# A change to a kernel

A Trainium2 kernel in Tile. Each change is traced through the code before it is run; then its result is given, and at the end why.

## The inputs

From the reference program:

~~~python
D_MODEL = 1024
BATCH = 1
SEQ = 256
DEPTH = 2
HEAD_DIM = 64
A_HEADS = 8
A_KV_HEADS = 2
A_GROUP = A_HEADS // A_KV_HEADS
A_WINDOW = 128
A_BLOCK = 128
A_BAND_BLOCKS = 3
B_HEADS = 8
GRID_W = 64
B_MAX_ROWS = 8
B_WIN_C = 16
B_QBLOCK_C = 16
B_KBAND_C = 32
FFN_HIDDEN = -(-8 * D_MODEL // (3 * 256)) * 256
ROPE_THETA = 10000.0
EPS = 1e-6
NEG = -1e30
A_Q_W = A_HEADS * HEAD_DIM
A_KV_W = A_KV_HEADS * HEAD_DIM
B_W = B_HEADS * HEAD_DIM
IN_WIDTHS = [A_Q_W, A_KV_W, A_KV_W, B_W, B_W, B_W, D_MODEL, D_MODEL]
IN_COLS = sum(IN_WIDTHS)
IN_SPLITS = np.cumsum(IN_WIDTHS)[:-1].tolist()
N_HEADS_A = 8
HEAD_DIM_A = 64
D_A = N_HEADS_A * HEAD_DIM_A
ATTN_PATTERNS = ((128, 1), (512, 4), (2048, 16))
ATTN_BLOCK = 128
NUM_BUCKETS = 32
MAX_DISTANCE = 2048
N_HEADS_M = 4
HEAD_DIM_M = 128
D_M = N_HEADS_M * HEAD_DIM_M
CONV_K = 4
MLSTM_CHUNK = 128
P_IN = 3 * D_A + 2 * D_M
D_FF = 2816
N_EXPERTS = 8
TOP_K = 2
D_FF_E = 3584
N_DENSE = (DEPTH + 1) // 2
N_MOE = DEPTH // 2
def setup_inputs(seed=0):
    out = dict(first_inputs(seed))
    for name, value in second_inputs(seed + 1).items():
        if name != "x":
            out[name + "_2"] = value
    return out
def setup_inputs(seed=0):
    import zlib
    import numpy as np
    out = dict(_drawn_inputs(seed))
    spreads = {}
    factors = {'attn_norm_g': 7.415,
     'q_norm_a': 8.0,
     'k_norm_a': 8.0,
     'sink_a': 8.0,
     'q_norm_b': 8.0,
     'k_norm_b': 8.0,
     'rel_bias_b': 2.836,
     'rel_bias_2': 3.507,
     'b_gate_2': 8.0,
     'conv_b_2': 8.0,
     'm_norm_g_2': 25.453,
     'router_b_2': 8.0}
    for name, (base, spread) in spreads.items():
        noise = np.random.default_rng([zlib.crc32(name.encode()), seed]).standard_normal(out[name].shape)
        drawn = base * np.exp(spread * noise) if base else spread * noise
        out[name] = __import__('jax').numpy.asarray(drawn.astype(out[name].dtype))
    for name, factor in factors.items():
        out[name] = (out[name] * factor).astype(out[name].dtype)
    return out
~~~

## The kernel

This version passes the check below. Parts that the changes do not touch are left out, as marked.

~~~python
import contextlib
import math
import numpy as np
import concourse.bass as bass
import concourse.tile as tile
from concourse import mybir
F32 = mybir.dt.float32
F32R = mybir.dt.float32r
I32 = mybir.dt.int32
AF = mybir.ActivationFunctionType
ALU = mybir.AluOpType
AX = mybir.AxisListType
S, D, NL, FF, FE, NE = 256, 1024, 2, 2816, 3584, 8
NEG = -1e30
ALPHA = (2.0 * NL) ** 0.25
TWO_PI = 2.0 * math.pi
MAGIC = 12582912.0
_BUFS = {
    "raw": 4, "wh": 5, "wl": 5, "s2": 24, "bc": 2, "tiny": 40, "mm": 4, "ax": 4,
    "gqb": 2, "hg": 2, "ropeg": 4, "taps": 2, "wif": 2, "bif": 2, "stats": 2, "rms": 4,
}
_AHEAD = 3
_WAIT = {"g": 2, "h": 3, "y": 2, "a": 0, "q": 4, "k": 3, "b": 2, "s0": 1, "s1": 1, "s2": 2, "s3": 2, "o": 1, "mix": 3, "u": 3, "x": 2, "n0": 2, "n1": 1}
_WAIT.update({f"m{i}": 1 for i in range(15)})
_WAIT.update({"q": 5, "s3": 3, "n0": 3, "m0": 0, "m2": 2})
_PAIRS = 3
# ... lines 27 to 33 stand in the diff
def _constants():
    p = np.arange(128)
    cols = {}
    cols["ident"] = np.eye(128)
    cols["inv"] = np.tile((10000.0 ** (-np.arange(32, dtype=np.float64) / 32))[None, :], (128, 1))
    key = np.arange(S)[None, :]
    far = np.where(np.abs(key[:, :128] + 128 - p[:, None]) <= 128, 0.0, NEG)
    cols["mask"] = np.concatenate([far.T, np.zeros((128, 128)), far], axis=1)
    low = p[None, :] <= p[:, None]
    cols["cmask"] = np.where(low, 0.0, NEG)
    cols["cmaskT"] = np.where(low.T, 0.0, NEG)
    cols["upper"] = (p[:, None] <= p[None, :]).astype(float)
# ... lines 46 to 51 stand in the diff
        cols[k] = v.astype(np.float32)
        _COLS[k] = (at, at + v.shape[1])
        at += v.shape[1]
    return np.ascontiguousarray(np.concatenate(list(cols.values()), axis=1))
_CST = _constants()
def _multiplicity():
    p = np.arange(128)[:, None]
    dist = np.concatenate([p - np.arange(128)[None, :], p + 128 - np.arange(256)[None, :]], axis=1)
    c = (
        ((dist >= 0) & (dist <= 128)).astype(int)
# ... lines 62 to 64 left out
    return np.where(c > 0, np.log(np.maximum(c, 1)), NEG).astype(np.float32)
# ... lines 66 to 79 left out
class Weights:
    def __init__(self):
        self.pieces, self.parts = [], []
        self.size = {}
    def add(self, blocks, w, e):
        name = "wpre" if e is None else "wexp"
        per, sub = 2048 // w, 1024 // w
        for i in range(0, len(blocks), per):
            part = blocks[i : i + per]
            n = len(part)
            key = (name, e)
            at = self.size.get(key, 0)
            self.size[key] = at + 128 * n * w
            for j in range(0, n, sub):
                self.parts.append((len(self.pieces), j, min(sub, n - j)))
            self.pieces.append((name, e, at, n, w, part))
class Stream:
    def __init__(self, k, order, e=None):
        self.k, self.order, self.e = k, order, e
        self.used = self.split = self.loaded = self.over = 0
        self.raw, self.ready = {}, {}
        self.to_pool = 0
        self.done, self.held, self.lead = -1, True, _AHEAD
        self.slots, last, used = [], {}, {}
        ring, many = ["raw"] * _BUFS["raw"], {"raw": _BUFS["raw"], "s2": _GROUPS}
# ... lines 105 to 111 stand in the diff
            ring.append(a)
            used[a] = used.get(a, -1) + 1
            slot = a, used[a] % many.get(a, 1)
            self.slots.append((a, last.get(slot, -1)))
            last[slot] = i
    def room(self, a, n, w):
        k = self.k
        if a == "raw":
            return [k.tl(k.ring, "raw", [128, n, w])], n
        if a == "bc":
            return [k.row(1024).rearrange("p (n w) -> p n w", w=w) for _ in range(2)], 1024 // w
        if a == "s2":
            return [k.s2(1, 512) for _ in range(n)], 1
        at = 2048 * int(a)
        return [k.wide[:, at : at + n * w].rearrange("p (n w) -> p n w", w=w)], n
    def load(self, upto):
        k = self.k
        while self.loaded < len(self.order.pieces) and (self.loaded < upto or self.slots[self.loaded][1] <= self.done):
            if self.held and self.slots[self.loaded][0] == "bc":
                return
            name, e, at, n, w, _ = self.order.pieces[self.loaded]
            size = 128 * n * w
            a = self.slots[self.loaded][0]
            if name == "wpre":
                src = k.io[name][at : at + size].rearrange("(p n c) -> p n c", p=128, n=n)
            else:
                e = self.e if e < 0 else e
                src = k.io[name][bass.ds(e, 1), at : at + size].rearrange("o (p n c) -> (o p) n c", p=128, n=n)
            tiles, per = self.room(a, n, w)
            for i, raw in enumerate(tiles):
# ... lines 142 to 144 left out
    def ahead(self, upto):
        k = self.k
        nc = k.nc
        parts = self.order.parts
        while self.split < min(upto, len(parts)):
            p, j, m = parts[self.split]
# ... lines 151 to 153 left out
            wh = k.tl(k.ring, "wh", [128, m, w], F32R)
            wl = k.tl(k.ring, "wl", [128, m, w], F32R)
            engine = nc.gpsimd if self.to_pool > 0 or e is not None and self.split % _EVERY == 0 else nc.vector
            self.to_pool -= 1
            step = min(m, per)
            for i in range(0, m, step):
# ... lines 160 to 162 left out
                engine.tensor_tensor(l, raw, h.bitcast(F32), op=ALU.subtract)
            self.ready[self.split] = [(wh[:, i], wl[:, i]) for i in range(m)]
            self.split += 1
            if self.split == len(parts) or parts[self.split][0] != p:
# ... lines 167 to 176 left out
class Transposed:
    def __init__(self, k, make):
        self.k, self.make = k, make
        self.tiles = None
        self.gens, self.r, self.rh = {}, [None, None], [None, None]
    def parts(self):
        if self.tiles is None:
            k = self.k
            self.tiles = [k.tl(k.keep, tag, [128, 8, S], F32R) for tag in ("xTh", "xTl")]
        return self.tiles
    def feed(self, t, n):
        self.gens[t, n] = None
        self.gens[t, n] = self.k.go(self.make(t, n, self))
    def cut(self, t, n, src):
        hi, lo = (a[:, 4 * n : 4 * n + 4, 128 * t : 128 * t + 128] for a in self.parts())
        self.k.split_T(lambda i: src[:, 128 * i : 128 * i + 128], 4, hi, lo)
    def all(self):
        self.k.finish(*self.gens.values())
    def __call__(self, t, k):
        self.k.finish(self.gens[t, k // 4])
        hi, lo = self.parts()
        return hi[:, k, 128 * t : 128 * t + 128], lo[:, k, 128 * t : 128 * t + 128]
class Kernel:
    def __init__(self, tc, io, upto="all", orders=None):
        self.tc, self.nc, self.io = tc, tc.nc, io
        self.upto = upto
        self.dry = orders is None
        self.orders = [Weights(), Weights()] if orders is None else orders
# ... lines 205 to 209 left out
    def tl(self, pool, tag, shape, dt=F32):
        self.uid += 1
        if self.dry:
            return _Nothing()
        return pool.tile(list(shape), dt, tag=tag, name=f"{tag}_{self.uid}", bufs=_BUFS.get(tag, 1))
    def s2(self, *shape, dt=F32):
        return self.tl(self.work, "s2", [128, *shape], dt)
    def row(self, *shape):
        return self.tl(self.work, "bc", [128, *shape])
    def tiny(self, *shape):
        return self.tl(self.small, "tiny", [128, *shape])
    def ax(self, *shape):
        return self.tl(self.psum, "ax", [128, *shape])
    def mm(self, *shape):
        return self.tl(self.psum, "mm", [128, *shape])
    def c(self, name):
        a, b = _COLS[name]
        return self.cst[:, a:b]
    def bcast_row(self, dst, src, queue=None):
        (queue or self.nc.gpsimd).dma_start(dst, src.partition_broadcast(128))
    def go(self, gen):
        self.side.append(gen)
        self.step(gen)
        return gen
# ... lines 234 to 242 left out
    def wait(self, name):
        for _ in range(_WAIT[name]):
# ... lines 245 to 255 left out
    def parts(self, n, w=512):
        sub = 1024 // w
        for j in range(0, n, sub):
            m = min(sub, n - j)
            yield j, ([(_Nothing(), _Nothing())] * m if self.dry else self.stream.next())
# ... lines 261 to 263 left out
    def mac(self, out, x, w, first, last):
        nc = self.nc
        (xh, xl), (wh, wl) = x, w
        nc.tensor.matmul(out, xh, wh, start=first, stop=False)
        nc.tensor.matmul(out, xh, wl, start=False, stop=False)
        nc.tensor.matmul(out, xl, wh, start=False, stop=last)
    def project(self, lhs, nk, cols, done, k0=0, w=512, outer=0):
        self.begin([(128 * (k0 + k), cols) for k in range(nk)], w)
        sub = 1024 // w
        out = [None, None]
        def part(t, j, blocks):
            if out[t] is None:
                out[t] = self.mm(w)
            for i, b in enumerate(blocks):
# ... lines 278 to 284 left out
        gen = self.parts(nk, w)
        for _ in range(inner):
# ... lines 287 to 290 left out
        rest = list(gen)
        for t in range(2):
            for j, blocks in rest:
# ... lines 294 to 296 left out
    def project_T(self, xT, arr, l, c0, done):
        nc = self.nc
        self.begin([(128 * k, [(arr, (l,), c0, 512)]) for k in range(8)])
        out = [self.mm(2, S) for _ in range(2)]
        xT.all()
        hi, lo = xT.parts()
        for j, blocks in self.parts(8):
            for c in range(4):
                o = out[c // 2][:, c % 2]
                z = slice(128 * c, 128 * c + 128)
                for i, (wh, wl) in enumerate(blocks):
                    k = j + i
                    kw = dict(skip_group_check=True)
# ... lines 310 to 324 left out
    def rstd(self, ss, shape, scale, eps):
        nc = self.nc
        r = self.tiny(*shape)
        nc.gpsimd.tensor_scalar(r, ss, scale, eps, op0=ALU.mult, op1=ALU.add)
        mh = self.mhalf
        nc.gpsimd.tensor_tensor(r, r, mh.to_broadcast([128, *shape]), op=ALU.pow)
        return r
    def split_T(self, src, n, hi, lo, scale=None):
        nc = self.nc
        ps = self.ax(n, 128)
        for i in range(n):
            nc.tensor.transpose(ps[:, i], src(i), self.c("ident"))
        if scale is None:
            nc.scalar.copy(hi, ps)
            nc.vector.tensor_tensor(lo, ps, hi.bitcast(F32), op=ALU.subtract)
        else:
            nc.scalar.activation(hi, ps, AF.Copy, scale=scale)
            nc.vector.scalar_tensor_tensor(lo, ps, scale, hi.bitcast(F32), op0=ALU.mult, op1=ALU.subtract)
    def to_T(self, src, n, dst):
        nc = self.nc
        ps = self.ax(n, 128)
# ... lines 346 to 352 left out
    def scaled(self, g):
        ss = [self.tiny(2) for _ in range(2)]
        def f(t, n, xT):
# ... lines 356 to 359 left out
            junk = self.wide[:, 5648:5904].bitcast(mybir.dt.bfloat16)
            nc.scalar.activation(junk, self.x[t][:, z], AF.Square, accum_out=ss[t][:, n : n + 1])
            if n:
                s = ss[t]
                r = self.tl(self.small, "rms", [128, 2])
                nc.gpsimd.tensor_tensor(s[:, 0:1], s[:, 0:1], s[:, 1:2], op=ALU.add)
                nc.gpsimd.tensor_scalar(s[:, 0:1], s[:, 0:1], 1.0 / D, 1e-6, op0=ALU.mult, op1=ALU.add)
                nc.gpsimd.tensor_tensor(r[:, 0:1], s[:, 0:1], self.mhalf, op=ALU.pow)
                nc.gpsimd.tensor_scalar(r[:, 1:2], r[:, 0:1], 0.5, None, op0=ALU.mult)
                xT.r[t], xT.rh[t] = r[:, 0:1], r[:, 1:2]
# ... lines 370 to 376 stand in the diff
            V = nc.vector
            x = self.x[t]
            V.bn_stats(st[t][:, n], x[:, 512 * n : 512 * n + 512])
            if n == 0:
                yield from self.until_set(xT.gens, (t, 1))
                yield from self.until(xT.gens[t, 1])
                return
            mv = self.tiny(2)
            V.bn_aggr(mv, st[t])
            r = self.rstd(mv[:, 1:2], (1,), 1.0, 1e-5)
            if t == 0 and not self.dry:
                self.stream.to_pool = _POOL
            Z = [slice(512 * i, 512 * i + 512) for i in range(2)]
            for z in Z:
                V.scalar_tensor_tensor(x[:, z], x[:, z], mv[:, 0:1], g[:, z], op0=ALU.subtract, op1=ALU.mult)
            for z in Z:
                V.scalar_tensor_tensor(x[:, z], x[:, z], r, b[:, z], op0=ALU.mult, op1=ALU.add)
# ... lines 394 to 401 stand in the diff
            yield
    def rope_tables(self):
        nc = self.nc
        pos = self.tiny(2)
        V = nc.gpsimd
        V.tensor_copy(pos, self.pos)
        ang, n, nh, nl, t0 = [self.s2(2, 32) for _ in range(5)]
        def less(a, v):
            V.tensor_scalar(t0, a, v, None, op0=ALU.mult)
            V.tensor_tensor(ang, ang, t0, op=ALU.subtract)
# ... lines 412 to 414 left out
        V.tensor_scalar(n, n, MAGIC, None, op0=ALU.subtract)
        V.tensor_scalar(nh, n, 1.0 / 4096, MAGIC, op0=ALU.mult, op1=ALU.add)
        V.tensor_scalar(nh, nh, MAGIC, 4096.0, op0=ALU.subtract, op1=ALU.mult)
        V.tensor_tensor(nl, n, nh, op=ALU.subtract)
        rest, parts = TWO_PI, []
        for _ in range(4):
            m, e = math.frexp(rest)
            v = math.ldexp(round(math.ldexp(m, 11)), e - 11)
            parts.append(v)
            rest -= v
        for v in parts[:3]:
            for part in (nh, nl):
                less(part, v)
        less(n, parts[3])
        V.tensor_scalar(n, ang, 1.0 / TWO_PI, MAGIC, op0=ALU.mult, op1=ALU.add)
        V.tensor_scalar(n, n, MAGIC, None, op0=ALU.subtract)
        for v in parts:
            less(n, v)
        for _ in range(5):
            yield
        nc.vector.tensor_scalar(ang, ang, 3.1415925, -3.1415925, op0=ALU.min, op1=ALU.max)
        cos = self.tl(self.small, "cos", [128, 2, 32])
        sin = self.tl(self.small, "sin", [128, 2, 32])
        nsin = self.tl(self.small, "nsin", [128, 2, 32])
# ... lines 439 to 445 left out
    def rope_gains(self, g, scale):
        V = self.nc.vector
        gc = self.tl(self.small, "ropeg", [128, 2, 64])
        gs = self.tl(self.small, "ropeg", [128, 2, 64])
        for half in range(2):
            a = slice(32 * half, 32 * half + 32)
            b = slice(32 - 32 * half, 64 - 32 * half)
            ga = g[:, None, a].to_broadcast([128, 2, 32])
            gb = g[:, None, b].to_broadcast([128, 2, 32])
# ... lines 455 to 457 left out
    def head_norm(self, ps, nh, scale):
# ... lines 459 to 461 left out
        ss = self.tiny(nh)
        nc.scalar.activation(q, v, AF.Square, scale=scale)
        nc.vector.reduce_sum(ss, q, axis=AX.X)
# ... lines 465 to 469 left out
        nc.vector.tensor_tensor(q, v, r[:, :, None].to_broadcast([128, nh, 64]), op=ALU.mult)
        return q
    def rope(self, qn, nh, gains, t, out):
        V = self.nc.vector
        gc, gs = gains
        sw = self.s2(nh, 64)
        V.tensor_tensor(
            sw.rearrange("p h (two d) -> p h two d", two=2),
            qn.rearrange("p h (two d) -> p h two d", two=2)[:, :, ::-1, :],
            gs[:, t].rearrange("p (two d) -> p two d", two=2)[:, None].to_broadcast([128, nh, 2, 32]),
            op=ALU.mult,
        )
        V.tensor_tensor(qn, qn, gc[:, t, None].to_broadcast([128, nh, 64]), op=ALU.mult)
        V.tensor_tensor(out, qn, sw, op=ALU.add)
    def softmax_pair(self, t, h0, q, k, v, bias, nk, sink, o):
        nc = self.nc
        V = nc.vector
        nt = nk // 128
        ps = self.ax(2, nk)
# ... lines 489 to 493 left out
        mx, nm, den = self.tiny(2), self.tiny(2), self.tiny(2)
        for i in range(2):
            h = h0 + 2 * i
            V.tensor_tensor_reduce(
                out=P[:, i], in0=ps[:, i], in1=bias(t, h), scale=1.0,
                scalar=sink[:, h : h + 1] if sink is not None else -3e38,
# ... lines 500 to 503 left out
        for i in range(2):
            nc.scalar.activation(P[:, i], P[:, i], AF.Exp, bias=nm[:, i : i + 1], accum_out=den[:, i : i + 1])
        if sink is not None:
            es = self.tiny(2)
            V.tensor_tensor(es, sink[:, h0 : h0 + 3 : 2], mx, op=ALU.subtract)
            nc.scalar.activation(es, es, AF.Exp)
            V.tensor_tensor(den, den, es, op=ALU.add)
        V.reciprocal(den, den)
# ... lines 512 to 522 left out
        V.tensor_tensor(o[:, h0 : h0 + 3 : 2], po, den[:, :, None].to_broadcast([128, 2, 64]), op=ALU.mult)
    def attention(self, deps, q, k, v, bias, nk, sink, y, beside=None):
# ... lines 525 to 528 left out
        o, left = {}, {0: 4, 1: 4}
        while jobs or live:
            for item in list(live):
# ... lines 532 to 534 left out
                except StopIteration:
                    live.remove(item)
                    left[t] -= 1
                    if left[t] == 0:
                        self.go(self.heads_out(o[t], y, t))
# ... lines 540 to 547 left out
        while len(y) < 2 or any(e is None for e in y.values()):
# ... lines 549 to 556 left out
    def ffn(self, xT, gate_up, down, first, nxt):
# ... lines 558 to 563 left out
        for seg in (6, 5):
            uT = {}
            def hidden(j, t, ps):
                u = self.s2(2, 256)
                if xT.r[t] is None:
# ... lines 569 to 578 left out
            def start(j):
                return lambda t, ps: gens.__setitem__((j, t), self.go(hidden(j, t, ps)))
            for j in range(done, done + seg):
                cols = [(ga, gi, g0 + 256 * j, 256), (ua, ui, u0 + 256 * j, 256)]
                self.project(xT, 8, cols, start(j), outer=4 if j == 0 else 0)
# ... lines 584 to 600 left out
    def branches(self, G, which, l):
        V = self.nc.vector
        for br, (wait, y, arr, side) in enumerate(which):
# ... lines 604 to 606 left out
            for n in range(2):
                def gated(t, ps):
# ... lines 609 to 611 left out
                    if br:
                        V.tensor_tensor(G[t][:, 512 * n : 512 * n + 512], G[t][:, 512 * n : 512 * n + 512], G[t][:, D + 512 * n : D + 512 * n + 512], op=ALU.add)
                        self.mixed[t, n] = self.go(self.mix(G, t, n))
# ... lines 615 to 624 left out
    def heads_g(self, l):
        hg = self.tl(self.small, "hg", [128, 264])
        self.bcast_row(hg, self.io["heads_g"][l])
        return hg
    def first_block(self, l, xT, nxt, heads):
        nc = self.nc
        V = nc.vector
        io = self.io
        x = self.x
        hg = heads
        bias = self.wide[:, 0:3072]
        nc.gpsimd.dma_start(bias, io["bias_b"][l])
# ... lines 637 to 639 left out
        gqb = self.tl(self.small, "gqb", [128, 64])
        G = [self.tl(self.keep, f"gate{t}", [128, 2 * D]) for t in range(2)]
# ... lines 642 to 670 left out
        later = lambda f: lambda t, ps: prep.append(self.go(f(t, ps)))
# ... lines 672 to 675 left out
        self.project(xT, 8, W(1792, 512), keep_v, outer=4)
        self.project(xT, 8, W(0, 512), later(prep_q))
        self.project(xT, 8, W(512, 256), later(prep_k), w=256)
# ... lines 679 to 714 left out
        self.bcast_row(g, io["ffn_g"][l])
        xT = Transposed(self, self.scaled(g))
# ... lines 717 to 723 left out
    def log_sigmoid(self, f, shape):
        nc = self.nc
        V = nc.vector
        e, z, q, p = [self.tiny(*shape) for _ in range(4)]
        V.tensor_scalar(e, f, -1.0, None, op0=ALU.mult)
        V.tensor_tensor(e, e, f, op=ALU.min)
        nc.scalar.activation(e, e, AF.Exp)
        yield
        V.tensor_scalar(z, e, 2.0, None, op0=ALU.add)
        V.reciprocal(z, z)
        V.tensor_tensor(z, z, e, op=ALU.mult)
        V.tensor_tensor(q, z, z, op=ALU.mult)
# ... lines 736 to 741 left out
        V.tensor_tensor(p, p, z, op=ALU.mult)
        V.tensor_scalar(e, f, 0.0, None, op0=ALU.min)
        V.tensor_tensor(e, e, p, op=ALU.subtract)
# ... lines 745 to 748 left out
        V = nc.vector
# ... lines 750 to 757 left out
        V.scalar_tensor_tensor(a, th, 1.0, a, op0=ALU.add, op1=ALU.mult)
        xx[h] = d
    def mlstm(self, l, deps, xx, thz, mg, bif, wif, out):
        nc = self.nc
        V, T = nc.vector, nc.tensor
        sc = 128.0 ** -0.5
        wm = []
        for i in range(3):
            w = self.s2(4, 128)
            nc.gpsimd.dma_start(w, self.io["w_m"][l, :, 4 * i : 4 * i + 4])
# ... lines 768 to 772 left out
        for h in range(4):
            ps = self.ax(2, S)
            T.matmul(ps[:, 0], wm[0][:, h], xcs[h], start=True, stop=True)
            T.matmul(ps[:, 1], wm[1][:, h], xcs[h], start=True, stop=True)
# ... lines 777 to 780 left out
        for h0 in range(0, 4, 2):
            ps, d = self.ax(2, S), self.s2(2, S)
            for h in range(2):
                T.matmul(ps[:, h], wm[2][:, h0 + h], xms[h0 + h], start=True, stop=True)
# ... lines 785 to 787 left out
        psg = self.ax(2, 8)
        for t in range(2):
            z = slice(128 * t, 128 * t + 128)
            for i in range(12):
                src = (qk[i % 4][:, 0], qk[i % 4][:, 1], vT[i % 4])[i // 4]
                T.matmul(psg[:, t], src[:, z], wif[:, i], start=i == 0, stop=i == 11)
        gi, gf = self.tiny(2, 4), self.tiny(2, 4)
        V.tensor_tensor(gi, psg[:, :, 0:4], bif[:, None, 0:4].to_broadcast([128, 2, 4]), op=ALU.add)
        V.tensor_tensor(gf, psg[:, :, 4:8], bif[:, None, 4:8].to_broadcast([128, 2, 4]), op=ALU.add)
        yield from self.wait("m3")
        vv = self.wide[:, 3072:5136].rearrange("p (n h d) -> p n h d", n=4, h=4)
        vx = []
        for t in range(2):
            ps = self.ax(4, 128)
            for h in range(4):
                T.matmul(ps[:, h], xms[h][:, 128 * t : 128 + 128 * t], wm[2][:, h], start=True, stop=True)
# ... lines 804 to 808 left out
        ps = self.ax(4, 128)
        for h in range(4):
            T.matmul(ps[:, h], xcs[h][:, 0:128], wm[1][:, h], start=True, stop=True)
        kt = self.s2(4, 128)
        nc.scalar.activation(kt, ps, AF.Copy, scale=0.5 * sc)
        lf = yield from self.log_sigmoid(gf, (2, 4))
        ps = self.ax(3, 4)
        for t in range(2):
            T.matmul(ps[:, t], self.c("upper"), lf[:, t], start=True, stop=True)
        T.matmul(ps[:, 2], self.c("ones"), lf[:, 0], start=True, stop=True)
        b, r, mp = self.tiny(3, 4), self.tiny(2, 4), self.tiny(2, 4)
        V.tensor_copy(b, ps)
        V.tensor_tensor(r, gi, b[:, 0:2], op=ALU.subtract)
# ... lines 822 to 824 left out
        for t in range(2):
            z = slice(128 * t, 128 * t + 128)
            mx = self.tiny(4)
            A, W = self.s2(4, 128), self.s2(4, 128)
            ps = self.ax(4, 128)
            for h in range(4):
                T.transpose(ps[:, h], r[:, t, h : h + 1].to_broadcast([128, 128]), self.c("ident"))
# ... lines 832 to 837 left out
            pss = self.ax(4, 128)
            for h in range(4):
                T.matmul(pss[:, h], qk[h][:, 1, z], qk[h][:, 0, z], start=True, stop=True)
            yield from self.wait("m7")
            for h in range(4):
                T.transpose(ps[:, h], mx[:, h : h + 1].to_broadcast([128, 128]), self.c("ident"))
            V.tensor_tensor(A, self.c("cmaskT")[:, None].to_broadcast([128, 4, 128]), ps, op=ALU.subtract)
            if t == 0:
                V.tensor_tensor(mp[:, 1], b[:, 2], ps[:, :, 127], op=ALU.add)
            for h in range(4):
                nc.scalar.activation(A[:, h], A[:, h], AF.Exp, bias=r[:, t, h : h + 1])
            em = self.tiny(4)
            V.tensor_tensor(em, b[:, t], mx, op=ALU.add)
            nc.scalar.activation(em, em, AF.Exp, scale=-1.0)
            if t:
                iw = self.tiny(4)
                V.tensor_tensor(iw, mp[:, 1], mx, op=ALU.subtract)
                nc.scalar.activation(iw, iw, AF.Exp)
# ... lines 856 to 859 left out
            for h0 in range(0, 4, 2):
                ps = self.ax(2, 129)
                for h in range(2):
                    T.matmul(ps[:, h], W[:, h0 + h], vx[t][:, h0 + h], start=True, stop=True)
                nc.scalar.copy(num[:, h0 : h0 + 2], ps)
            yield from self.wait("m10")
            if t == 0:
                V.tensor_tensor(kt, kt, A[:, :, 127:128].to_broadcast([128, 4, 128]), op=ALU.mult)
                yield from self.wait("m11")
                C = vv[:, 3]
                for h0 in range(0, 4, 2):
                    ps = self.ax(2, 129)
                    for h in range(2):
                        T.matmul(ps[:, h], kt[:, h0 + h], vx[0][:, h0 + h], start=True, stop=True)
                    nc.scalar.copy(C[:, h0 : h0 + 2], ps)
            else:
                for h0 in range(0, 4, 2):
                    ps = self.ax(2, 129)
                    for h in range(2):
                        T.matmul(ps[:, h], qk[h0 + h][:, 0, z], C[:, h0 + h], start=True, stop=True)
# ... lines 880 to 882 left out
            den = self.tiny(4)
# ... lines 884 to 886 left out
            V.reciprocal(den, den)
            y = self.s2(4, 128)
            mv, st = self.tiny(4, 2), self.tl(self.small, "stats", [128, 4, 6])
            V.tensor_tensor(y, num[:, :, 0:128], den[:, :, None].to_broadcast([128, 4, 128]), op=ALU.mult)
# ... lines 891 to 893 left out
            rs = self.rstd(mv[:, :, 1], (4,), 1.0, 1e-5)
            yield from self.wait("m13")
            for h in range(4):
                V.tensor_scalar(y[:, h], y[:, h], mv[:, h, 0:1], rs[:, h : h + 1], op0=ALU.subtract, op1=ALU.mult)
# ... lines 898 to 904 left out
    def ln_rows(self, l, i):
        g, b = self.row(D), self.row(D)
        self.bcast_row(g, self.io["ln_g"][l, i])
        self.bcast_row(b, self.io["ln_b"][l, i])
        return g, b
    def second_block(self, l, xT):
        nc, io = self.nc, self.io
        V = nc.vector
        x = self.x
        taps = self.tl(self.small, "taps", [128, 4, 5])
        nc.gpsimd.dma_start(taps, io["taps"][l])
        wif = self.tl(self.small, "wif", [128, 12, 8])
        nc.gpsimd.dma_start(wif, io["w_if"][l])
        bif = self.tl(self.small, "bif", [128, 8])
        self.bcast_row(bif, io["b_if"][l])
        mg = self.wide[:, 5136:5648]
        self.bcast_row(mg, io["m_g"][l])
        if l == 0:
            self.bias2 = self.wide[:, 0:3072].rearrange("p (a b) -> p a b", a=8)
            nc.gpsimd.dma_start(self.bias2, io["bias_d"])
            lc = self.s2(384)
            nc.gpsimd.dma_start(lc, io["lc"])
            nc.gpsimd.tensor_tensor(self.bias2, self.bias2, lc[:, None].to_broadcast([128, 8, 384]), op=ALU.add)
        bias = self.bias2
        G = [self.tl(self.keep, f"gate{t}", [128, 2 * D]) for t in range(2)]
        xx, thz, convs = {}, {}, []
        def conv(c, ps):
            for i in range(2):
                convs.append(self.go(self.conv(ps[:, i], taps[:, c + i], c + i, xx, None)))
# ... lines 934 to 939 left out
        M = self.go(self.mlstm(l, convs, xx, thz, mg, bif, wif, ym))
# ... lines 941 to 955 left out
        A = self.go(self.attention(
# ... lines 957 to 962 left out
        for n in range(2):
            bg = self.row(D)
            self.bcast_row(bg, io["b_gate"][l, n])
            for j in range(2):
                def gate(t, ps):
                    g = G[t][:, D * n + 512 * j : D * n + 512 * j + 512]
                    V.tensor_tensor(g, ps, bg[:, 512 * j : 512 * j + 512], op=ALU.add)
                    nc.scalar.activation(g, g, AF.Tanh, scale=0.5)
                self.project(xT, 8, [("w_gate_2", (l,), D * n + 512 * j, 512)], gate)
        if l % 2:
            self.load_router()
# ... lines 974 to 980 stand in the diff
                V.scalar_tensor_tensor(xs, xs, ALPHA, ps, op0=ALU.mult, op1=ALU.add)
                xT.feed(t, n)
            self.project(self.mixed_lhs, 8, [("w_o_2", (l,), 512 * n, 512)], add, outer=4 if n else 0)
        if l % 2 == 0:
            g, b = self.ln_rows(l, 1)
            nxt = Transposed(self, self.normed(g, b))
            self.ffn(xT, (("ffn_w13_2", (l // 2,), 0), ("ffn_w13_2", (l // 2,), FF)), ("ffn_w2_2", (l // 2,)), ALPHA, nxt)
            return nxt
        if self.upto == "pre":
            xT.all()
            for t in range(2):
                nc.sync.dma_start(io["out"][128 * t : 128 * t + 128], x[t])
            return
        self.last_norm(*self.moe(xT, l))
    def last_norm(self, g, b):
        nc = self.nc
        V = nc.vector
        st, mv, r, m = [], [], [], []
        for t in range(2):
            st.append(self.tiny(2, 6))
            mv.append(self.tiny(2))
# ... lines 1002 to 1005 left out
        for t in range(2):
            for n in range(2):
                z = slice(512 * n, 512 * n + 512)
                x = self.x[t][:, z]
                V.scalar_tensor_tensor(x, x, mv[t][:, 0:1], g[:, z], op0=ALU.subtract, op1=ALU.mult)
                V.scalar_tensor_tensor(x, x, r[t], b[:, z], op0=ALU.mult, op1=ALU.add)
            nc.sync.dma_start(self.io["out"][128 * t : 128 * t + 128], self.x[t])
    def load_router(self):
        nc, io = self.nc, self.io
        V = nc.vector
        rw = self.s2(8, 8)
        nc.gpsimd.dma_start(rw, io["router_w"])
# ... lines 1018 to 1047 stand in the diff
            v, at, oh = self.tiny(2), self.tiny(2), self.tiny(2, 8)
            V.reduce_max(v, L, axis=AX.X)
            V.tensor_tensor(oh, L, v[:, :, None].to_broadcast(bc), op=ALU.is_equal)
            V.tensor_tensor(oh, oh, rev, op=ALU.mult)
# ... lines 1052 to 1087 stand in the diff
        oh = self.s2(4, 128, dt=F32R)
        for t in range(2):
            V.tensor_scalar(oh[:, t], self.c("iota"), key[:, t], None, op0=ALU.is_equal)
        yield
        rows = []
        for n in range(2):
            ps = self.ax(512)
            z = slice(512 * n, 512 * n + 512)
            i = 0
            for t in range(2):
                for src in (self.xh, self.xl):
                    T.matmul(ps, oh[:, t], src[:, t, z], start=i == 0, stop=i == 3)
                    i += 1
            rows.append(self.s2(512))
            self.evac(rows[n], ps)
            yield
        ps = self.ax(2, 128)
        for t in range(2):
            T.transpose(ps[:, t], oh[:, t].bitcast(F32), self.c("ident"))
        nc.scalar.copy(oh[:, 2:4], ps)
        both = self.tl(self.keep, ("xTh", "xTl")[side], [128, 2, 8, 128], F32R)
        for n in range(2):
            yield from self.wait("g")
            z = slice(4 * n, 4 * n + 4)
            self.split_T(lambda i: rows[n][:, 128 * i : 128 * i + 128], 4, both[:, 0, z], both[:, 1, z])
        got += [oh, both[:, 0], both[:, 1]]
    def expert(self, e, got, gate, between):
        nc = self.nc
        V, T = nc.vector, nc.tensor
        gen, parts = got
        self.finish(gen)
        oh, xh, xl = (_Nothing(),) * 3 if self.dry else parts
# ... lines 1120 to 1128 left out
        def scatter(n, ps):
            yh, yl = self.s2(512, dt=F32R), self.s2(512, dt=F32R)
            nc.scalar.copy(yh, ps)
            V.tensor_tensor(yl, ps, yh.bitcast(F32), op=ALU.subtract)
            yield from self.wait("y")
            for t in range(2):
                ps = self.ax(512)
                T.matmul(ps, oh[:, 2 + t], yh, start=True, stop=False)
                T.matmul(ps, oh[:, 2 + t], yl, start=False, stop=True)
                xs = self.x[t][:, 512 * n : 512 * n + 512]
                V.scalar_tensor_tensor(xs, ps, gate[:, t], xs, op0=ALU.mult, op1=ALU.add)
# ... lines 1140 to 1142 left out
        for j in range(nj):
# ... lines 1144 to 1147 left out
            for k0, blocks in self.parts(8):
                for i, b in enumerate(blocks):
                    k = k0 + i
                    self.mac(ps, (xh[:, k], xl[:, k]), b, k == 0, k == 7)
                if k == 7:
                    gens[j] = self.go(hidden(j, ps))
# ... lines 1154 to 1156 left out
        for n in range(2):
            self.begin([(128 * k, [("exp_w2_2", (0,), 512 * n, 512)]) for k in range(nk)], e=e)
            ps = self.mm(512)
            for k0, blocks in self.parts(nk):
                for i, b in enumerate(blocks):
                    k = k0 + i
                    self.finish(gens[k // 2])
                    d = hT[k // 2]
                    self.mac(ps, (d[:, k % 2], d[:, 2 + k % 2]), b, k == 0, k == nk - 1)
                if k == nk - 1:
                    last = self.go(scatter(n, ps))
                self.tick()
                self.used()
        return nxt, last
    def moe(self, xT, l):
# ... lines 1172 to 1188 stand in the diff
        self.finish(last)
        n = nc.values_load(self.most[0:1, 0:1], min_val=0, max_val=S)
        with tc.If(n > 128):
            V.tensor_scalar(self.key, self.key, -128.0, None, op0=ALU.add)
            with tc.For_i(0, NE) as e, self.again(e):
                got = []
                gen = self.go(self.gather(col(self.key, 0), 0, got))
                _, last = self.expert(-1, (gen, got), col(self.gate, 0), lambda: None)
                self.finish(last)
                for a in (self.key, self.gate):
                    spare = self.tiny(2, 8)
# ... lines 1200 to 1204 left out
        before = self.order, self.stream
# ... lines 1206 to 1209 left out
    def run(self):
        nc, tc, io = self.nc, self.tc, self.io
        with tc.tile_pool(name="keep", bufs=1) as self.keep, tc.tile_pool(name="ring", bufs=1) as self.ring, \
             tc.tile_pool(name="work", bufs=1) as self.work, tc.tile_pool(name="small", bufs=1) as self.small, \
             tc.tile_pool(name="psum", bufs=4, space=bass.MemoryType.PSUM) as self.psum, tc.manual_schedule():
            self.pos = self.tl(self.small, "posi", [128, 2], I32)
            nc.gpsimd.dma_start(self.pos, io["pos"])
            heads = self.heads_g(0)
            self.x = [self.tl(self.keep, f"x{t}", [128, D]) for t in range(2)]
            self.wide = self.tl(self.work, "wide", [128, 6144])
            self.cst = self.tl(self.keep, "cst", [128, _CST.shape[1]])
            g = self.row(D)
            nc.sync.dma_start(self.x[0], io["x"][0:128])
            nc.sync.dma_start(self.cst[:, 0:160], io["cst"][:, 0:160])
            self.bcast_row(g, io["attn_g"][0], nc.sync)
            nc.sync.dma_start(self.x[1], io["x"][128:256])
            if not self.dry:
                self.stream.load(2)
            nc.sync.dma_start(self.cst[:, 160:], io["cst"][:, 160:])
            if not self.dry:
                self.stream.load(_BUFS["raw"])
            self.mhalf = self.tl(self.small, "mhalf", [128, 1])
            nc.gpsimd.memset(self.mhalf, -0.5)
            xT = Transposed(self, self.scaled(g))
# ... lines 1234 to 1237 left out
            self.tables = self.go(self.rope_tables())
            for l in range(NL):
                if l:
                    heads = self.heads_g(l)
                if l + 1 < NL:
                    g = self.row(D)
                    self.bcast_row(g, io["attn_g"][l + 1])
                    nxt = Transposed(self, self.scaled(g))
                else:
                    nxt = Transposed(self, self.plain)
                self.first_block(l, xT, nxt, heads)
                xT = nxt
                if self.upto == f"a{l}":
                    xT.all()
                    for t in range(2):
                        nc.sync.dma_start(io["out"][128 * t : 128 * t + 128], self.x[t])
# ... lines 1254 to 1257 left out
def _bias_b(rb):
    p = np.arange(128)
    rl, qc = p // 64, p % 64
    j = np.arange(6)[None, :, None]
    kc = np.arange(64)[None, None, :]
    dr = j + 5 - rl[:, None, None]
    dc = kc - qc[:, None, None] + 15
    cs = np.clip(qc - 8, 0, 48)[:, None, None]
    valid = (kc >= cs) & (kc < cs + 16) & (j >= 0)
    n = rb.shape[2] * rb.shape[3]
    at = np.where(valid, dr * rb.shape[3] + np.clip(dc, 0, 30), n)
    flat = np.concatenate([rb.reshape(2, 8, n), np.full((2, 8, 1), NEG, np.float32)], axis=2)
    got = flat[:, :, at]
    return np.ascontiguousarray(got.transpose(0, 2, 1, 3, 4)).reshape(2, 128, 8 * 6 * 64)
def _bias_d(rb):
    p = np.arange(128)[:, None]
    dist = np.concatenate([p - np.arange(128)[None, :], p + 128 - np.arange(256)[None, :]], axis=1)
    d = np.maximum(dist, 0)
    far = np.log(np.maximum(d, 16).astype(np.float32) / np.float32(16)) / np.float32(math.log(128)) * np.float32(16)
    bucket = np.where(d < 16, d, np.minimum(16 + far.astype(np.int32), 31))
    return rb[bucket].transpose(0, 2, 1)
def _small(inp):
    a = {}
    a["x"] = inp["x"].reshape(S, D)
    a["pos"] = inp["positions"].reshape(2, 128).T
    a["cst"] = _CST
    a["lc"] = _multiplicity()
    a["attn_g"] = inp["attn_norm_g"]
    a["ffn_g"] = inp["ffn_norm_g"]
    a["heads_g"] = np.concatenate([inp[k] for k in ("q_norm_a", "k_norm_a", "q_norm_b", "k_norm_b", "sink_a")], axis=1)
    a["bias_b"] = _bias_b(inp["rel_bias_b"])
    a["bias_d"] = _bias_d(inp["rel_bias_2"])
    a["taps"] = np.concatenate([inp["conv_w_2"], inp["conv_b_2"][:, None]], axis=1).reshape(2, 5, 4, 128).transpose(0, 3, 2, 1)
    w_m = np.concatenate([inp["w_qk_m_2"].reshape(2, 8, 128, 128), inp["w_v_m_2"]], axis=1)
    a["w_m"] = w_m.transpose(0, 2, 1, 3)
    a["w_if"] = inp["w_if_2"].reshape(2, 12, 128, 8).transpose(0, 2, 1, 3)
    a["b_if"] = inp["b_if_2"]
    a["m_g"] = inp["m_norm_g_2"]
# ... lines 1296 to 1302 stand in the diff
def _pack(out, order, inp, name, e):
    for n, at_e, at, nb, w, part in order.pieces:
        if (n, at_e) != (name, e):
            continue
        rows = []
        for k0, cols in part:
            rows.append(np.concatenate([inp[r[0]][r[1]][k0 : k0 + 128, r[2] : r[2] + r[3]] for r in cols], axis=1))
        block = np.concatenate(rows, axis=1)
        out[at : at + block.size] = block.reshape(-1)
def build(inp, upto="all"):
    import concourse.bacc as bacc
    nc = bacc.Bacc("TRN2", target_bir_lowering=False, num_devices=1)
    arrays = _small(inp)
    io = {k: nc.dram_tensor(f"in_{k}", v.shape, mybir.dt.from_np(v.dtype), kind="ExternalInput").ap() for k, v in arrays.items()}
    sizes = {"wpre": (sum(int(np.prod(inp[k].shape)) for k in _PRE),), "wexp": (NE, 3 * D * FE)}
    for k, shape in sizes.items():
        io[k] = nc.dram_tensor(f"in_{k}", shape, F32, kind="ExternalInput").ap()
    io["out"] = nc.dram_tensor("out_0_dram", (S, D), F32, kind="ExternalOutput").ap()
    dry = Kernel(_Nothing(), {k: _Nothing() for k in io}, upto)
    dry.run()
    with tile.TileContext(nc) as tc:
        Kernel(tc, io, upto, dry.orders).run()
    arrays["wpre"] = np.zeros(sizes["wpre"], np.float32)
    arrays["wexp"] = np.zeros(sizes["wexp"], np.float32)
    _pack(arrays["wpre"], dry.orders[0], inp, "wpre", None)
    for e in range(NE):
        _pack(arrays["wexp"][e], dry.orders[0], {n: inp[n][:, e] for n in ("exp_w13_2", "exp_w2_2")}, "wexp", 0)
    return nc, {f"in_{k}": v for k, v in arrays.items()}
def kernel(**inputs):
    from concourse.bass_utils import run_bass_kernel_spmd
    nc, arrays = build({k: np.asarray(v) for k, v in inputs.items()})
    r = run_bass_kernel_spmd(nc, [arrays], core_ids=[0])
    return r.results[0]["out_0_dram"].reshape(1, S, D)
~~~

## The check

Each version is built for the chip and then run in the instruction-level simulator with its race detector on. The run must end, and the outputs must be finite and agree with the reference within bounds. A version can fail by a data race, a semaphore race, a deadlock, NaN or inf, wrong values, a read of memory that it has not written, or a refusal by the build. The simulator fills memory that was never written with NaN and refuses most reads of bytes that still belong to an earlier tile. Tile gives a tile its slot at its first write; tiles of one tag take their slots in the order in which the code first writes them, while other ready work may be reordered; a deadlock over slots is found when the kernel is built.

## Change 1, to the kernel above

~~~diff
--- before.py
+++ after.py
@@ -27,7 +27,7 @@
 _BESIDE = 1
 _POOL = 2
 _EVERY = 10
-_EXTRA = ["0", "1", "2", "s2", "bc"]
+_EXTRA = ["0", "1", "2", "s2"]
 _LEAD = 4
 _GROUPS = 1
 _COLS = {}
@@ -46,6 +46,7 @@
     cols["supper"] = (p[:, None] < p[None, :]).astype(float)
     cols["ones"] = np.ones((128, 128))
     cols["iota"] = np.tile(p[None, :] + 1.0, (128, 1))
+    cols["fold"] = (p[:, None] % 8 == np.arange(8)[None, :]).astype(float)
     cols["rev8"] = np.tile((8.0 - np.arange(8))[None, :], (128, 1))
     at = 0
     for k, v in cols.items():
@@ -105,7 +106,7 @@
         wide = e is None
         for i, piece in enumerate(order.pieces):
             if wide and piece[0] == "wexp":
-                ring, wide = _EXTRA + ring, False
+                ring, wide = _EXTRA + ring + ["bc"], False
             if i == len(order.pieces) - 12:
                 ring = [a for a in ring if a != "bc"]
             a = ring.pop(0)
@@ -370,7 +371,7 @@
             yield from self.wait("x")
             xT.cut(t, n, xg)
         return f
-    def normed(self, g, b, also=None):
+    def normed(self, g, b, routed=False):
         st = [self.tiny(2, 6) for _ in range(2)]
         def f(t, n, xT):
             nc = self.nc
@@ -394,8 +395,11 @@
             for i in range(2):
                 yield from self.wait("n1" if i else "n0")
                 xT.cut(t, i, x[:, Z[i]])
-            if also is not None:
-                also(t)
+            if routed:
+                self.routed(t, xT)
+                if t:
+                    for t in range(2):
+                        self.split_x(t)
         return f
     def until_set(self, d, key):
         while key not in d:
@@ -974,7 +978,7 @@
         self.mixed, self.mixed_T = {}, {}
         self.branches(G, ((M, ym, "w_br_m_2", 1), (A, ya, "w_br_a_2", 0)), l)
         g, b = self.ln_rows(l, 0)
-        xT = Transposed(self, self.normed(g, b, None if l % 2 == 0 else self.split_x))
+        xT = Transposed(self, self.normed(g, b, l % 2 == 1))
         for n in range(2):
             def add(t, ps):
                 xs = x[t][:, 512 * n : 512 * n + 512]
@@ -1018,30 +1022,31 @@
         rs = self.tl(self.small, "r_w", [128, 8, 16], F32R)
         nc.scalar.copy(rs[:, :, 0:8], rw)
         V.tensor_tensor(rs[:, :, 8:16], rw, rs[:, :, 0:8].bitcast(F32), op=ALU.subtract)
-        rb = self.tl(self.small, "r_b", [128, 8])
-        self.bcast_row(rb, io["router_b"])
+        rb = self.tl(self.small, "r_b", [16, 1])
+        nc.gpsimd.dma_start(rb, io["router_b"])
         self.router = rs, rb
-    def split_x(self, t):
-        nc = self.nc
+        self.logits = self.ax(2, 8)
+    def routed(self, t, xT):
+        nc = self.nc
+        T = nc.tensor
+        rs, rb = self.router
+        ps = self.ax(128)
+        for k in range(8):
+            for i, a in enumerate(xT.parts()):
+                T.matmul(ps[0:16], rs[:, k], a[:, k, 128 * t : 128 * t + 128], start=k == i == 0, stop=k == 7 and i == 1)
+        both = self.tl(self.small, f"r_l{t}", [16, 128])
+        nc.vector.tensor_scalar(both, ps[0:16], rb, None, op0=ALU.add)
+        T.matmul(self.logits[:, t], both, self.c("fold")[0:16], start=t == 0, stop=True, skip_group_check=True)
         if t == 0:
             self.xh = self.tl(self.keep, "gate0", [128, 2, D], F32R)
             self.xl = self.tl(self.keep, "gate1", [128, 2, D], F32R)
+    def split_x(self, t):
+        nc = self.nc
         nc.scalar.copy(self.xh[:, t], self.x[t])
         nc.vector.tensor_tensor(self.xl[:, t], self.x[t], self.xh[:, t].bitcast(F32), op=ALU.subtract)
-    def route(self, xT):
-        nc, io = self.nc, self.io
+    def route(self):
+        nc = self.nc
         V, T = nc.vector, nc.tensor
-        x = self.x
-        rs, rb = self.router
-        L = self.tiny(2, 8)
-        for t in range(2):
-            ps = self.ax(16)
-            for k in range(8):
-                xh, xl = xT(t, k)
-                T.matmul(ps, xh, rs[:, k], start=k == 0, stop=False)
-                T.matmul(ps, xl, rs[:, k], start=False, stop=k == 7)
-            V.tensor_tensor(L[:, t], ps[:, 0:8], rb, op=ALU.add)
-            V.tensor_tensor(L[:, t], L[:, t], ps[:, 8:16], op=ALU.add)
         bc = [128, 2, 8]
         rev = self.c("rev8")[:, None].to_broadcast(bc)
         def top(L):
@@ -1052,36 +1057,41 @@
             V.reduce_max(at, oh, axis=AX.X)
             V.tensor_tensor(oh, oh, at[:, :, None].to_broadcast(bc), op=ALU.is_equal)
             return v, oh
-        v1, o1 = top(L)
-        V.scalar_tensor_tensor(L, o1, -3e38, L, op0=ALU.mult, op1=ALU.add)
-        v2, o2 = top(L)
-        e, w = self.tiny(2), self.tiny(2)
-        V.tensor_tensor(e, v2, v1, op=ALU.subtract)
-        nc.scalar.activation(e, e, AF.Exp)
-        V.tensor_scalar(w, e, 1.0, None, op0=ALU.add)
-        V.reciprocal(w, w)
-        V.tensor_tensor(e, e, w, op=ALU.mult)
         keep = lambda n: self.tl(self.small, n, [128, 2, 8])
         gate, sel, key = keep("r_gate"), keep("r_sel"), keep("r_key")
+        L = self.tiny(2, 8)
+        v1, o1 = top(self.logits)
+        V.scalar_tensor_tensor(L, o1, -3e38, self.logits, op0=ALU.mult, op1=ALU.add)
+        v2, o2 = top(L)
         V.tensor_tensor(sel, o1, o2, op=ALU.add)
-        V.tensor_tensor(o1, o1, w[:, :, None].to_broadcast(bc), op=ALU.mult)
-        V.tensor_tensor(o2, o2, e[:, :, None].to_broadcast(bc), op=ALU.mult)
-        V.tensor_tensor(gate, o1, o2, op=ALU.add)
         ps = self.ax(3, 8)
         T.matmul(ps[:, 0], self.c("supper"), sel[:, 0], start=True, stop=True)
         T.matmul(ps[:, 1], self.c("ones"), sel[:, 0], start=True, stop=False)
         T.matmul(ps[:, 1], self.c("supper"), sel[:, 1], start=False, stop=True)
         V.scalar_tensor_tensor(key, ps[:, 0:2], 1.0, sel, op0=ALU.add, op1=ALU.mult)
         self.gate, self.key = gate, key
-        ps = self.ax(8)
-        T.matmul(ps, self.c("ones"), sel[:, 0], start=True, stop=False)
-        T.matmul(ps, self.c("ones"), sel[:, 1], start=False, stop=True)
-        most = self.tiny(1)
-        V.reduce_max(most, ps, axis=AX.X)
         self.most = self.tl(self.small, "r_most", [128, 1], I32)
-        V.tensor_copy(self.most, most)
+        def rest():
+            for _ in range(8):
+                yield
+            e, w = self.tiny(2), self.tiny(2)
+            V.tensor_tensor(e, v2, v1, op=ALU.subtract)
+            nc.scalar.activation(e, e, AF.Exp)
+            V.tensor_scalar(w, e, 1.0, None, op0=ALU.add)
+            V.reciprocal(w, w)
+            V.tensor_tensor(e, e, w, op=ALU.mult)
+            V.tensor_tensor(o1, o1, w[:, :, None].to_broadcast(bc), op=ALU.mult)
+            V.tensor_tensor(o2, o2, e[:, :, None].to_broadcast(bc), op=ALU.mult)
+            V.tensor_tensor(gate, o1, o2, op=ALU.add)
+            ps = self.ax(8)
+            T.matmul(ps, self.c("ones"), sel[:, 0], start=True, stop=False)
+            T.matmul(ps, self.c("ones"), sel[:, 1], start=False, stop=True)
+            most = self.tiny(1)
+            V.reduce_max(most, ps, axis=AX.X)
+            V.tensor_copy(self.most, most)
         for t in range(2):
-            V.tensor_scalar(x[t], x[t], ALPHA, None, op0=ALU.mult)
+            nc.gpsimd.tensor_scalar(self.x[t], self.x[t], ALPHA, None, op0=ALU.mult)
+        return rest()
     def gather(self, key, side, got):
         nc = self.nc
         V, T = nc.vector, nc.tensor
@@ -1172,17 +1182,18 @@
         nc, tc = self.nc, self.tc
         V = nc.vector
         xT.all()
+        rest = self.route()
+        col = lambda a, e: a[:, :, e : e + 1]
+        def gather(e):
+            got = []
+            return self.go(self.gather(col(self.key, e), e % 2, got)), got
+        got = gather(0)
+        self.go(rest)
         if not self.dry:
             self.stream.held, self.stream.lead = False, _BUFS["wh"]
             self.stream.load(0)
             self.stream.ahead(self.stream.used + self.stream.lead)
             self.stream.lead = _LEAD
-        self.route(xT)
-        col = lambda a, e: a[:, :, e : e + 1]
-        def gather(e):
-            got = []
-            return self.go(self.gather(col(self.key, e), e % 2, got)), got
-        got = gather(0)
         for e in range(NE):
             got, last = self.expert(e, got, col(self.gate, e), lambda: gather(e + 1) if e + 1 < NE else None)
         rows = self.ln_rows(l, 1)
@@ -1296,7 +1307,7 @@
     a["b_gate"] = inp["b_gate_2"].reshape(2, 2, D)
     a["ln_g"], a["ln_b"] = inp["ln_g_2"], inp["ln_b_2"]
     a["router_w"] = inp["router_w_2"][0].reshape(8, 128, 8).transpose(1, 0, 2)
-    a["router_b"] = inp["router_b_2"][0]
+    a["router_b"] = np.concatenate([inp["router_b_2"][0], np.zeros(8, np.float32)])[:, None]
     return {k: np.ascontiguousarray(v) for k, v in a.items()}
 _PRE = ("w_in", "w_proj_a", "w_proj_b", "w_out", "w_gate", "w_up", "w_down",
         "w_in_2", "w_gate_2", "w_br_a_2", "w_br_m_2", "w_o_2", "ffn_w13_2", "ffn_w2_2")
~~~

### Trace

1. The hunks, in order.
- `_EXTRA` loses "bc". The ring becomes `_EXTRA + ring + ["bc"]`, so only the order of weight slots changes.
- `_constants` gains `fold`, 8 columns in tile `cst`.
- `normed` takes `routed`. It calls `self.routed(t, xT)`, then `split_x` for both t in the t=1 generator.
- `load_router`: `r_b` becomes [16, 1], filled by a plain DMA. `self.logits = self.ax(2, 8)` is named there.
- `routed`: one `ax` tile, new tags `r_l0` and `r_l1` of [16, 128] F32, and a fold matmul into `logits`.
- `route`: reads logits from PSUM and returns generator `rest`. The x scaling moves to gpsimd.
- `moe`: route and gather(0) come before the stream load; `rest` is queued.
- `_small`: `router_b` becomes (16, 1), padded with eight zeros.

2. Router arithmetic. `T.matmul(ps[0:16], rs[:, k], a[...])` has lhsT [128,16] F32R and rhs [128,128] F32R, giving 16x128. `start=k == i == 0` holds only at k=0, i=0; the stop falls at k=7, i=1. Rows 0-7 hold the hi weights and rows 8-15 the lo weights. The bias is a [16,1] fp32 scalar with zeros in rows 8-15. `fold[p, j]` is 1 for p%8==j, so K=16 sums rows j and j+8: logits plus one bias. Both operands of the fold matmul are F32 and start at partition 0. The values agree with the removed code.

3. Does `start=t == 0` leave stale data for t=1? The t=0 matmul clears the bits of the whole bank in all four quadrants and sets columns 0-7. The t=1 matmul writes columns 8-15 without start, where the bits are clear. By the Trainium skill's PSUM page it overwrites there. M=128, so no quadrant is left partly covered. No other tile shares the bank while logits lives.

4. Can logits starve `ax`, which has 4 slots? It gets its slot at its first write, in routed(0). Before its readers in `route`, the t=1 generator writes two cut tiles and one routed tile, each evacuated by instructions that do not depend on logits. The next `ax(3, 8)` is written after the last logits reader. Even a strict rotation of four works: positions 1, 2, 3, then 4, which needs logits free. PSUM totals mm 4 + ax 4 = 8 banks.

5. Producer order. Both `xT.cut(t, i, ...)` calls precede `self.routed(t, xT)` in the same generator, so all eight k of half t are written. `split_x(0)` now runs after routed(1); x[0] was normalised in the earlier t=0 generator. `self.xh` is created at t=0. Reusing `t` in the inner loop is harmless because nothing follows it. `xT.all()` precedes `route`.

6. PSUM operands in `route`. `tensor_tensor(oh, L, v...)` and `scalar_tensor_tensor(L, o1, -3e38, self.logits)` each have one PSUM input on VectorE. Its limit is one, so they are legal. Gpsimd touches only `self.x[t]`, in SBUF. That scaling follows the split_x reads in the code, and the tracked dependencies order it.

7. Is `gate` written before scatter reads it? `rest` yields 8 times and `self.go` takes the first step. Expert 0 runs nj=14 groups of 4 parts before its down projection, far beyond 9 steps if each part ticks. The tick body is left out. `sel` is computed before `o1` is overwritten. `self.most` is read after all eight experts. Held `tiny` tiles number about seven of 40.

8. Stream order. `held` still stops a "bc" piece until `moe`, so the g and b rows of ln_rows(l, 0) are safe. "bc" now sits behind five minus one extras and the raw ring, and the `last` bookkeeping uses the same ring to record reuse. The middle of that loop is left out; nothing printed breaks.

9. SBUF, in bytes per partition, before the change. raw 4x8192 = 32768. wh and wl 2x5x4096 = 40960 (73728). s2 24x2048 = 49152 (122880). bc 8192 (131072). wide 24576 (155648). x0 and x1 8192 (163840). gate0 and gate1 16384 (180224). xTh and xTl 16384 (196608). cst: 128+32+384+128+128+128+128+128+128+8 = 1320 columns = 5280 (201888).

10. Small pool, each tile padded to 32 B. tiny 40x64 = 2560 (204448). gqb 512 (204960). hg 2x1056 = 2112 (207072). ropeg 2048 (209120). taps 2x96 = 192 (209312). wif 768 (210080). bif 64 (210144). stats 192 (210336). rms 4x32 = 128 (210464). cos, sin, nsin 768 (211232). r_w 512 (211744). r_b 32 (211776). r_gate, r_sel, r_key 192 (211968). r_most, posi, mhalf 96 (212064).

11. The limit. The Trainium skill's SBUF page gives 224 KiB active less 16 KiB of descriptor scratch: 229376 - 16384 = 212992. The version before fits with 928 B spare, consistent with its passing.

12. After the change. `fold` adds 8x4 = 32. `r_l0` and `r_l1` are [16, 128] F32 under separate tags in a pool that stays open: 512 B each, reserved on all partitions however few rows are used, so 1024. `r_b` falls from 32 B to 4 B, still 32 padded. The total is 212064 + 32 + 1024 = 213120, which is 128 B over 212992.

13. Does a reused slot absorb them? xh and xl reuse tags gate0 and gate1, but `r_l{t}` is used nowhere else in the printed code, and no removed tile had its own tag: the old L was a `tiny`. Left-out lines can only add to the sum.

14. How firm is the excess? Unpadded, taps, rms, r_b, r_most, posi and mhalf save 32+96+28+28+24+28 = 236 B. That gives 212884, inside the limit by 108 B. The verdict therefore depends on the 32 B padding or on any other small reservation. The allocator does pad SBUF tiles to 32 B, so the padded sum is the one to use. The skill gives the limit as about 208 KiB, which leaves some doubt.

15. Weighing. Values, PSUM bits, `ax` slots and operand rules all close. The one open finding is space: the two router staging tiles take 1024 B where 928 B were spare, and `fold` takes 32 more. A refusal for lack of SBUF space would come first, at the build, on every schedule. If the real limit has about 128 B more room, the version would be expected to pass. The forecast is a build refusal, with moderate confidence.

Verdict before the run: the build refuses it (chance of passing: 42 in 100).

### Result

The version was refused by the build.

~~~text
ValueError: Not enough space for pool "small" with 10.9375 kb per partition, max_allocated=0 in MemoryType.SB. There was 10.65625 kb per partition left
  Pool allocated at kernel.py:1224
  line 1344, in kernel: nc, arrays = build({k: np.asarray(v) for k, v in inputs.items()})
  line 1335, in build: Kernel(tc, io, upto, dry.orders).run()
  line 1223, in run: with tc.tile_pool(name="keep", bufs=1) as self.keep, tc.tile_pool(name="ring", bufs=1) as self.ring, \
~~~

## Trying a fix

Step 12 found this fault. Pool "small" sums to 11200 B, the 10.9375 kb of the message, 1024 of them `r_l0` and `r_l1`; 10.65625 kb, 10912 B, were left. The excess is 288 B, so one 512 B tag must go. `routed` uses each tile only briefly.

~~~diff
--- before.py
+++ after.py
@@ -1035,5 +1035,5 @@
             for i, a in enumerate(xT.parts()):
                 T.matmul(ps[0:16], rs[:, k], a[:, k, 128 * t : 128 * t + 128], start=k == i == 0, stop=k == 7 and i == 1)
-        both = self.tl(self.small, f"r_l{t}", [16, 128])
+        both = self.tl(self.small, "r_l", [16, 128])
         nc.vector.tensor_scalar(both, ps[0:16], rb, None, op0=ALU.add)
         T.matmul(self.logits[:, t], both, self.c("fold")[0:16], start=t == 0, stop=True, skip_group_check=True)
~~~

One tag with one slot takes pool "small" to 10688 B against 10912 B left, 224 B to spare. The t=1 tile must wait for the t=0 fold matmul, which stands earlier in the code and needs nothing from t=1, so no slot cycle should arise. The remaining risk is a fault that the refusal hid, in `logits` holding an `ax` slot or in the later writes of `rest`; the trace closed both. Chance of passing: 82 in 100.

The patched version passed the check.

The run confirms that the space fits and that the shared "r_l" slot ends in neither a deadlock nor a race in the simulator; the patched version was not run on a chip. The patch cures the fault. It gives up two staging tiles live at once. "must go" is too strong: five fewer `tiny` slots would free 320 B, untried. "the trace closed both" is wrong for `rest`: step 7 left the tick body open.

## Why change 1 failed

A pool that stays open reserves the slots of each of its tags for the whole run, and a tile of few rows takes its full free size on all 128 partitions. That is a rule of the allocator; the room comes from the message. Before the change the printed tags of the small pool summed to 10176 B, with 768 B to spare. The staging values did not exist then: the logits went straight into a `tiny` tile, whose slots were already counted.

On a chip. The build refuses this version, so no program exists and nothing reaches a chip.

The trace in hindsight. The forecast was right and the cause is the real one. The pool sum of step 10, the 1024 B of step 12 and step 13 decided it.

Step 11, "928 B spare": 768 B. Step 12, "128 B over": 288 B. The message implies 201920 + 10912 = 212832 B in all on the trace's own count of the other pools, against the assumed 212992; the source of these 160 B is not shown. Step 14, "inside the limit by 108 B": the unpadded 212884 is 52 B over, so "depends on the 32 B padding" is false too. Step 15 repeats "928 B" and "about 128 B more room"; 288 B were needed.

Step 7 rested on the left-out tick body. Step 8, "The middle of that loop is left out": the diff prints lines 105 to 111, so the ring loop can be read whole. The patched version keeps the logits bank, the `rest` generator and the ring order of the weights, which settles the doubt of step 7 for the simulator.

To carry over. When a change adds tags (an f-string can make several), slots or larger tiles to a pool that stays open in a nearly full SBUF, add up the pool's slots in bytes, counting a few-row tile at its full free size on all partitions. Treat 208 KiB as an upper figure: here the room was 160 B smaller than 208 KiB less the printed tiles of the other pools.
